# A change to a kernel

A Trainium2 kernel in Tile. Each change is traced through the code before it is run; then its result is given, and at the end why.

## The inputs

From the reference program:

~~~python
D_MODEL = 1024
BATCH = 1
SEQ = 1024
DEPTH = 2
DEC_BATCH = 8
DEC_SEQ = 16
PAST_LEN = 256
CHUNK = 64
HEAD_DIM = 64
N_A_LAYERS = DEPTH // 2
N_B_LAYERS = DEPTH - N_A_LAYERS
N_HEADS_A = 16
N_KV_A = 4
WINDOW = 128
A_BACK = WINDOW // CHUNK
N_HEADS_B = 16
B_BACK = 8
B_REACH = B_BACK * CHUNK
REL_CLIP = 128
N_BUCKETS = 32
T5_MAX_DIST = 128
D_FF = 2816
CONV_W = 3
LN_EPS = 1e-5
DEEPNORM_ALPHA = (2.0 * DEPTH) ** 0.25
DEEPNORM_BETA = (8.0 * DEPTH) ** -0.25
ATTN_SCALE = HEAD_DIM ** -0.5
NEG_INF = -1e30
kernel_name = 'yoco_streaming_swa_chunkband_encoder'
_drawn_inputs = setup_inputs
def setup_inputs(seed: int = 0) -> dict:
    key = jax.random.key(seed)
    ks = jax.random.split(key, 32)
    f32 = jnp.float32
    def nrm(k, shape, s):
        return jax.random.normal(k, shape, f32) * s
    a_rows = min(WINDOW, PAST_LEN)
    b_rows = min(B_REACH, PAST_LEN)
    beta = DEEPNORM_BETA
    return {
        'x_prompt': nrm(ks[0], (BATCH, SEQ, D_MODEL), 1.0),
        'x_sample': nrm(ks[1], (DEC_BATCH, DEC_SEQ, D_MODEL), 1.0),
        'c_prompt': nrm(ks[2], (BATCH, D_MODEL), 1.0),
        'c_sample': nrm(ks[3], (DEC_BATCH, D_MODEL), 1.0),
        'cache_a_k': nrm(ks[4], (N_A_LAYERS, DEC_BATCH, a_rows, N_KV_A, HEAD_DIM), 1.0),
        'cache_a_v': nrm(ks[5], (N_A_LAYERS, DEC_BATCH, a_rows, N_KV_A, HEAD_DIM), 1.0),
        'cache_b_k': nrm(ks[6], (DEC_BATCH, b_rows, N_HEADS_B, HEAD_DIM), 1.0),
        'cache_b_v': nrm(ks[7], (DEC_BATCH, b_rows, N_HEADS_B, HEAD_DIM), 1.0),
        'state_conv': nrm(ks[8], (DEPTH, DEC_BATCH, CONV_W - 1, 2 * D_FF), 1.0),
        'w_ada': nrm(ks[9], (DEPTH, D_MODEL, 6 * D_MODEL), 0.1 * D_MODEL ** -0.5),
        'b_ada': nrm(ks[10], (DEPTH, 6 * D_MODEL), 0.02),
        'ln_g': 1.0 + nrm(ks[11], (DEPTH, 2, D_MODEL), 0.02),
        'ln_b': nrm(ks[12], (DEPTH, 2, D_MODEL), 0.02),
        'w_qkv_a': nrm(ks[13], (N_A_LAYERS, D_MODEL, (N_HEADS_A + 2 * N_KV_A) * HEAD_DIM), D_MODEL ** -0.5),
        'w_o_a': nrm(ks[14], (N_A_LAYERS, N_HEADS_A * HEAD_DIM, D_MODEL), beta * (N_HEADS_A * HEAD_DIM) ** -0.5),
        'sinks_a': nrm(ks[15], (N_A_LAYERS, N_HEADS_A), 0.5),
        't5_table': nrm(ks[16], (N_BUCKETS, N_HEADS_A), 0.5),
        'w_ada_kv': nrm(ks[17], (D_MODEL, 2 * D_MODEL), 0.1 * D_MODEL ** -0.5),
        'b_ada_kv': nrm(ks[18], (2 * D_MODEL,), 0.02),
        'w_kv_b': nrm(ks[19], (D_MODEL, 2 * N_HEADS_B * HEAD_DIM), D_MODEL ** -0.5),
        'w_q_b': nrm(ks[20], (N_B_LAYERS, D_MODEL, N_HEADS_B * HEAD_DIM), D_MODEL ** -0.5),
        'w_o_b': nrm(ks[21], (N_B_LAYERS, N_HEADS_B * HEAD_DIM, D_MODEL), beta * (N_HEADS_B * HEAD_DIM) ** -0.5),
        'relpos_b': nrm(ks[22], (N_B_LAYERS, N_HEADS_B, 2 * REL_CLIP + 1), 0.5),
        'w_up': nrm(ks[23], (DEPTH, D_MODEL, 2 * D_FF), D_MODEL ** -0.5),
        'conv_w': nrm(ks[24], (DEPTH, CONV_W, 2 * D_FF), CONV_W ** -0.5),
        'conv_b': nrm(ks[25], (DEPTH, 2 * D_FF), 0.02),
        'w_down': nrm(ks[26], (DEPTH, D_FF, D_MODEL), beta * D_FF ** -0.5),
    }
def setup_inputs(seed=0):
    import zlib
    import numpy as np
    out = dict(_drawn_inputs(seed))
    spreads = {}
    factors = {'sinks_a': 61.937, 'relpos_b': 3.168, 'conv_b': 6.106, 't5_table': 2.885}
    for name, (base, spread) in spreads.items():
        noise = np.random.default_rng([zlib.crc32(name.encode()), seed]).standard_normal(out[name].shape)
        drawn = base * np.exp(spread * noise) if base else spread * noise
        out[name] = __import__('jax').numpy.asarray(drawn.astype(out[name].dtype))
    for name, factor in factors.items():
        out[name] = (out[name] * factor).astype(out[name].dtype)
    return out
~~~

## The kernel

This version passes the check below. Parts that the changes do not touch are left out, as marked.

~~~python
import math
from contextlib import ExitStack
import numpy as np
import concourse.bass as bass
import concourse.tile as tile
from concourse import mybir
from concourse.masks import make_identity
F32 = mybir.dt.float32
F32R = mybir.dt.float32r
AF = mybir.ActivationFunctionType
ALU = mybir.AluOpType
D = 1024
# ... lines 13 to 15 left out
NFF = 22
BLK = ((0, 384), (384, 384), (768, 384))
ALPHA = 4.0 ** 0.25
SCALE = 0.125
EPS = 1e-5
NP = (10, 6)
SB = ([0, 1, 2, 3], [0, 1, 2, 3])
TB = ([5, 6], [5, 6])
OB = ([7], [7])
LAG = (3, 2)
# ... lines 26 to 36 stand in the diff
for c in range(5):
    QAT[8 * c] = [(c + 1, None)]
    for j, k in enumerate((1, 3, 6)):
        QAT[8 * c + k] = [(c + 1, j)]
QAT.update({40: [(6, None)], 41: [(6, 0)], 43: [(6, 1)], 46: [(6, 2)], 48: [(7, None), (7, 0)], 49: [(7, 1)], 50: [(7, 2)]})
OAT = {51: (0, 1, 2), 52: (3,), 53: (4,), 54: (5,), 55: (6,)}
CAT = {52: 0, 53: 1, 54: 2, 55: 3, 56: 4, 57: 5, 58: 6}
WAT = {52: 0, 54: 1, 56: 3, 59: 2}
ITEMS = [24 + 3 * k for k in range(8)] + [51 + (3 * k) // 2 for k in range(8)]
EL = "p"
VA = (4, 5, 6, 7)
BIG = 1e30
class Ring:
    def __init__(self, items, first=()):
        self.items = items
        self.first = list(first)
        self.i = 0
    def next(self):
        if self.first:
            return self.first.pop(0)
        r = self.items[self.i % len(self.items)]
        self.i += 1
        return r
class Arena:
# ... lines 61 to 67 left out
    def ring(self, k, n):
        return Ring([self.take(n) for _ in range(k)])
# ... lines 70 to 82 left out
class Trunk:
    def __init__(self, ctx, tc, I, O):
        self.tc = tc
        self.nc = tc.nc
        self.I = I
        self.O = O
        nc = self.nc
# ... lines 90 to 106 stand in the diff
        ca = Arena(C)
        self.ident = ca.take(128)
        make_identity(nc, self.ident)
        self.adaT = ca.take(1008)
        self.lnT = ca.take(64)
        self.cT = ca.take(256)
        self.gbr = ca.ring(2, 144)
        self.sink = ca.take(18)
        self.sinkH = self.adaT[:, 992:1008]
        self.st = ca.ring(3, 12)
        self.sm = ca.ring(16, 2)
        self.PS = psp.tile([128, 8, 512], F32, name="PS")
        R = (256, 1024)
        self.kH = [dr.tile([2, R[l], 1024], F32, name=f"kH{l}") for l in range(2)]
        self.kS = [dr.tile([R[l], 128], F32, name=f"kS{l}") for l in range(2)]
        self.vH = [dr.tile([1024, R[l] // 64, 128], F32, name=f"vH{l}") for l in range(2)]
        self.vS = [dr.tile([128, R[l]], F32, name=f"vS{l}") for l in range(2)]
        self.oN = dr.tile([7, 128, 1024], F32, name="oN")
        self.oSD = dr.tile([4, 128, 128], F32, name="oSD")
        self.rD = [dr.tile([16, 1024], F32, name=f"rD{l}") for l in range(2)]
        self.xd = [dr.tile([TOK, D], F32, name=f"xd{i}") for i in range(3)]
# ... lines 128 to 133 stand in the diff
        self.ska = dr.tile([16, 128 * 384], F32, name="ska")
        self.skb = dr.tile([16, 128 * 768], F32, name="skb")
# ... lines 136 to 141 stand in the diff
        nc = self.nc
        if eng == "a":
            nc.scalar.copy(out, in_)
        elif eng == "v":
            nc.vector.tensor_copy(out, in_)
        else:
            nc.gpsimd.tensor_copy(out, in_)
    def eng(self, e):
        return self.nc.vector if e == "v" else self.nc.gpsimd
    def split(self, src, hi, lo, eh, el):
        self.copy(eh, hi, src)
        self.eng(el).tensor_sub(lo, src, hi.bitcast(F32))
    def wload(self, src, eh="a", el="p", dst=None):
        s = self.ws.next()
        self.nc.sync.dma_start(s, src)
        h, l = dst or self.wring.next()
        self.split(s, h, l, eh, el)
        self.step(self.bgrate)
        return h, l
# ... lines 161 to 172 left out
    def drain(self):
        while self.bg:
            for _ in self.bg.pop(0):
                pass
    def ada(self, gi, bank, ring=None):
        nc = self.nc
        ring = ring or self.ws
        ps = self.bank(bank)
        lead = [None] * 4
        for k in range(8):
            for hf in range(2):
                w = ring.next()
                nc.sync.dma_start(w, self.I["adaw"][gi, k, hf])
                for j in range(4):
                    with ExitStack() as es:
                        if lead[j] is not None:
                            es.enter_context(self.tc.issue_after(lead[j]))
                        if j:
                            es.enter_context(self.tc.high_priority())
                            es.enter_context(self.tc.issue_after(first))
                        mm = nc.tensor.matmul(
                            ps[32 * j : 32 * j + 32, hf * 256 : hf * 256 + 256],
                            self.cT[:, k * 32 : k * 32 + 32],
                            w[:, j * 256 : j * 256 + 256],
                            start=k == 0 and hf == 0,
                            stop=k == 7 and hf == 1,
                            tile_position=(0, 32 * j),
                            skip_group_check=True,
                        )
                    first = mm.ins if j == 0 else first
                    lead[j] = lead[j] or mm.ins
                yield
        row = ring.next()
        bsrc = self.I["adab"][gi : gi + 1, :]
        for j in range(4):
            nc.sync.dma_start(
                row[32 * j : 32 * j + 32, 512:1024].rearrange("p (h x) -> p h x", h=2),
# ... lines 210 to 212 left out
        gate = {1: (0, 0), 2: (1, 1), 5: (2, 0), 6: (3, 1)}.get(gi)
        if gate is not None:
            g, hf = gate
# ... lines 216 to 220 left out
        dst = self.adaT[:, gi * 144 : gi * 144 + 144].rearrange("p (h j i r) -> p h i j r", h=2, j=4, i=2)
        src = ps.rearrange("p (h i j r) -> p h i j r", h=2, i=2, j=4)
# ... lines 223 to 225 left out
    def affine(self, gi, v0, ln=None, e="p"):
        E = self.eng(e)
        t = self.gbr.next()
        G, B = t[:, 0:72], t[:, 72:144]
# ... lines 230 to 253 left out
    def mmT(self, w, out, s0, n):
        H = self.H
        i = 0
        for a, p in ((1, 0), (0, 1), (0, 0)):
            for k in range(8):
                mm = self.nc.tensor.matmul(
# ... lines 260 to 263 left out
    def mmX(self, out, t0, ws, kn, n):
        H = self.H
# ... lines 266 to 282 left out
    def kstore(self, l, c, bi, ps, tmp):
# ... lines 284 to 286 left out
        rows = slice(c * 128, c * 128 + 128)
        hl, t = tmp.next()
        m = min(n, 1024 - s0)
        hi, lo = hl[:, 0:m], hl[:, 384 : 384 + m]
# ... lines 291 to 302 left out
    def vproj(self, l, qs, banks, tmp, cut=NT):
        ws = [[self.wload(self.I[("wv0", "wv1")[l]][q, i]) for i in range(2)] for q in qs]
# ... lines 305 to 308 left out
    def vtile(self, l, q, t, w, banks, tmp):
        nc = self.nc
        o0 = (896, 512)[l]
        cs = slice(q * 256, q * 256 + 256)
        ps = self.bank(banks.next())
# ... lines 314 to 330 left out
    def attention(self, l, wk):
        nc, I = self.nc, self.I
# ... lines 333 to 347 left out
        x2 = Arena(self.X2)
# ... lines 349 to 375 left out
        E = self.ska if l == 0 else self.skb
# ... lines 377 to 397 left out
        self.wring = Ring(self.wslots[0:2])
# ... lines 399 to 556 left out
        def normalise(c, a, h):
            r = slice(64 * a, 64 * a + 64)
            q = slice(h * 512, h * 512 + 512)
            src = self.rD[l][2 * c + a : 2 * c + a + 1, q]
            st = nc.sync.dma_start(rb[r, :], bass.AP(src.tensor, src.offset, [[0, 64], [1, 512]]))
            self.lastdma = st.ins
            last = (c, a, h) == (7, 1, 1)
# ... lines 564 to 574 left out
        def ocast(c):
            hi, lo = oview(c)
# ... lines 577 to 607 left out
        def item_scores(x):
# ... lines 609 to 621 left out
            sm = self.sm.next()
# ... lines 623 to 653 left out
        def item_out(x):
# ... lines 655 to 672 left out
            elif l or s == 7:
                src = so if l else self.so
# ... lines 675 to 683 left out
        for c in range(8):
            for a in range(2):
                head = Head()
                head.c, head.a = c, a
                for h in range(2):
                    half = Half(c, a, h)
                    halves.append(half)
                    work += [Pair(head, g, half) for g in (2 * h, 2 * h + 1)]
        def finish(k):
            x = halves[k]
            values(x)
            if x.h:
# ... lines 696 to 698 left out
                elif l == 0 and c == 3:
# ... lines 700 to 708 left out
        items = [item(p, s) for p in range(2) for s in range(8)]
        self.wo = {}
        steps = []
        for i, x in enumerate(work):
# ... lines 713 to 716 left out
            for c, bi in QAT.get(i, ()) if l == 0 or i > 1 else ():
                if bi is None:
# ... lines 719 to 726 left out
            if not self.bg and len(sbk.items) == 4:
                sbk.items = [0, 1, 2, 3, 4]
            for _ in range(ITEMS.count(i)):
                steps += items.pop(0)
            for _ in range(min(len(steps), 1 + (len(steps) > 4) + (len(steps) > 8))):
# ... lines 732 to 738 left out
        assert not items
        for f in steps:
            f()
        sums(halves[-1])
        weigh(halves[-1])
        for k in range((len(work) - 2 - lag) // 2 + 1, len(halves)):
            finish(k)
    def kv(self, hmring):
# ... lines 747 to 753 stand in the diff
                return body[p][:, 0:1728].rearrange("p (k n) -> p k n", k=3)[:, ks, NB[n][2] : NB[n][3]]
            x = self.wslots[1][p][:, 512 : 512 + m] if n else body[p][:, 1728 : 1728 + m]
            return x.unsqueeze(1)
        T1S = F[:, 6180:8484].rearrange("p (k t i) -> p k t i", k=4, i=64)
        TT = self.tviews() + [T1]
        p1s = [F[:, 8484:8804], F[:, 8804:9060]]
        hl = [F[:, o : o + 1024].bitcast(F32R) for o in (9060, 10084)]
        hv, vv = Ring(hl), Ring([F[:, o : o + 512] for o in (11108, 11620)])
        X2 = self.X2
        last = self.wslots[2:4] + [(X2[:, o : o + 1024], X2[:, o + 1024 : o + 2048]) for o in (0, 2048)]
        def vload(ch, slots):
            return [self.wload(I["wv1"][ch, j], el="v", dst=d) for j, d in enumerate(slots)]
        def vtile(ch, t, w, bank):
            ps = self.bank(bank)
            self.mmX(ps, t * 128, w, 2, 512)
            ts = slice(t * 128, t * 128 + 128)
            if t < 8:
# ... lines 771 to 773 left out
                nc.scalar.copy(h4[:, :, 0, :], p3)
# ... lines 775 to 777 left out
                )
            if t >= 4:
                v = vv.next()
                cs = slice(ch * 512, ch * 512 + 512)
                nc.scalar.copy(v, ps)
                nc.sync.dma_start(O["vb"][t * 128 - 512 : t * 128 - 384, cs], v)
# ... lines 784 to 791 stand in the diff
        self.tsums(raws, order, T1S, TT)
        def kout(c, u):
            rows = slice(c * 128, c * 128 + 128)
            hi, lo = hl
            nc.scalar.copy(hi, u[:, 2:1026])
            nc.vector.tensor_sub(lo, u[:, 2:1026], hi.bitcast(F32))
            for x, t in enumerate((hi, lo)):
                nc.sync.dma_start(self.kH[1][x, rows, :], t.bitcast(F32))
            nc.sync.dma_start(O["kb"][rows, :], u[:, 514:1154])
            nc.sync.dma_start(self.kS[1][rows, :], u[:, 1026:1154])
        sub = Ring(self.subslots(self.wslots[0:2]).items[0:3])
        narrow = self.ws
        wide = Ring(narrow.items + [F[:, o : o + 1024] for o in (3876, 4900)])
        for m in range(4):
# ... lines 806 to 812 left out
            self.products(sa, sg, ua, ug, S, p1s, sub, TT, after, {0: "first", 3: "last"}.get(m))
            kout(2 * m, ua)
        self.ws = Ring(narrow.items + [F[:, o : o + 1024] for o in (6180, 11108)])
        w = vload(1, last)
        self.ws = narrow
        banks = Ring([6, 7, 0, 1, 2, 3, 4, 5])
        for t in range(NT):
            vtile(1, t, w, banks.next())
        self.load_hm(hmring, self.affine(4, (8, 9), 1))
    def load_hm(self, ring, aff):
        nc = self.nc
        G, B = aff
        for t in range(NT):
            s = ring.next()
            nc.sync.dma_start(s, self.hmD[t])
            s3 = s.rearrange("p (c t) -> p c t", t=128)
            if t < 8:
                for c in range(8):
                    nc.scalar.activation(s3[:, c, :], s3[:, c, :], AF.Identity, bias=B[:, c, 0:1], scale=G[:, c, 0:1])
            else:
                self.sample_affine(s3, s3, G, B, 0, 8, "v")
            sl = slice(t * 128, t * 128 + 128)
            self.split(s3, self.H[:, 0, :, sl], self.H[:, 1, :, sl], "a", "v")
    def ln_region(self):
        fa = Arena(self.F)
# ... lines 838 to 840 left out
        self.yg = y.ring(2, 384)
        self.at = y.ring(2, 384)
        for k in ("hf", "xr", "tmp"):
            setattr(self, k, fa.take(1024))
        self.E = fa.take(704)
        self.cw = fa.take(176)
        self.uo = [fa.take(198) for _ in range(2)]
        for k in ("gateS", "gateP", "lng", "lnb"):
            setattr(self, k, fa.take(1024))
        y = fa.take(1152)
        self.ya = Ring([y[:, i * 384 : i * 384 + 384] for i in range(3)])
        self.zt = fa.take(1024)
        assert fa.o <= self.NF, fa.o
    def ln_consts(self, l, i):
        self.ln_gates(l, i)
        self.ln_rows(l, i)
    def ln_gates(self, l, i):
        nc = self.nc
        g = self.gd[2 * l + i]
        nc.sync.dma_start(self.gateP, bass.AP(g.tensor, g.offset, [[0, 128], [1, D]]))
        nc.sync.dma_start(self.gateS, bass.AP(g.tensor, g.offset + D, [[D, 8], [0, 16], [1, D]]))
    def ln_rows(self, l, i):
        nc = self.nc
        ln = (2 * l + i) * 2
        for t, k in ((self.lng, ln), (self.lnb, ln + 1)):
            s = self.I["ln"][k : k + 1, :]
            nc.sync.dma_start(t, bass.AP(s.tensor, s.offset, [[0, 128], [1, D]]))
# ... lines 868 to 886 left out
    def norm_last(self, t, x, s, ydst, junk):
        nc = self.nc
        nc.vector.tensor_scalar_mul(s, s, -1.0 / D)
        rr, mm = self.sm.next(), self.sm.next()
        v, r, m = rr[:, 0:1], rr[:, 1:2], mm[:, 0:1]
        nc.scalar.activation(junk, x, AF.Square, bias=s, accum_out=v)
        nc.vector.tensor_scalar(v, v, 1.0 / D, EPS, op0=ALU.mult, op1=ALU.add)
        self.rsqrt(r, v)
        if t in VT:
            nc.vector.scalar_tensor_tensor(x, x, s, self.lng, op0=ALU.add, op1=ALU.mult)
            nc.vector.scalar_tensor_tensor(x, x, r, self.lnb, op0=ALU.mult, op1=ALU.add)
        else:
            nc.vector.tensor_mul(m, s, r)
            nc.scalar.activation(x, x, AF.Identity, bias=m, scale=r)
            nc.gpsimd.tensor_mul(x, x, self.lng)
            nc.vector.tensor_add(x, x, self.lnb)
        nc.sync.dma_start(ydst[t * 128 : t * 128 + 128, :], x)
    def norm_tail(self, t, x, xdst, aff, save, tb, eh, er, xrr, hfr, el="v", va=(), hdst=None):
        nc = self.nc
        mean, r = self.stats(x)
        nc.vector.tensor_scalar(x, x, mean, r, op0=ALU.subtract, op1=ALU.mult)
        sl = slice(t * 128, t * 128 + 128)
        if aff is not None:
            G, B = aff
            if save:
                zt = self.zt
            h3 = hfr.next().rearrange("p (c t) -> p c t", t=128)
            for hf in range(2):
                ps = self.bank(tb.next())
                for c in range(4):
                    nc.tensor.transpose(
                        ps[:, c * 128 : c * 128 + 128], x[:, (hf * 4 + c) * 128 : (hf * 4 + c) * 128 + 128], self.ident
                    )
                if t < 8:
                    for c in range(4):
                        cc = hf * 4 + c
                        src = ps[:, c * 128 : c * 128 + 128]
                        if cc in va:
                            nc.vector.tensor_scalar(
                                h3[:, cc, :], src, G[:, cc, 0:1], B[:, cc, 0:1], op0=ALU.mult, op1=ALU.add
                            )
                        else:
                            nc.scalar.activation(h3[:, cc, :], src, AF.Identity, bias=B[:, cc, 0:1], scale=G[:, cc, 0:1])
                else:
                    self.sample_affine(h3[:, hf * 4 : hf * 4 + 4, :], ps.rearrange("p (c t) -> p c t", t=128), G, B, hf * 4, 4, "v")
                if save:
                    nc.scalar.copy(zt[:, hf * 512 : hf * 512 + 512], ps)
            self.split(h3, self.H[:, 0, :, sl], self.H[:, 1, :, sl], eh, el)
            if hdst is not None:
                nc.sync.dma_start(hdst[t].rearrange("p (c t) -> p c t", t=128), h3)
            if save:
                nc.sync.dma_start(self.hmD[t], zt)
        xr = xrr.next() if xrr else x
        self.eng(er[0]).tensor_mul(xr, x, self.lng)
        self.eng(er[1]).tensor_add(xr, xr, self.lnb)
        nc.sync.dma_start(xdst[sl, :], xr)
    def sample_affine(self, dst, src, G, B, c0, nc_, e):
        E = self.eng(e)
# ... lines 945 to 951 left out
    def residual(self, t, xsrc, ring=None):
        x = (ring or self.xring).next()
        self.nc.sync.dma_start(x, xsrc[t * 128 : t * 128 + 128, :])
        return x
    def woload(self, l, i):
        X1, X2 = self.X1, self.X2
# ... lines 958 to 962 left out
    def out_proj(self, l, xsrc, xdst, aff):
        nc, I, H = self.nc, self.I, self.H
        w = [self.wo[i] if i in self.wo else self.woload(l, i) for i in range(8)]
        w0, w1 = w[0:4], w[4:8]
        self.wring = Ring(self.wslots[3:4] + self.wslots[0:3])
# ... lines 968 to 971 left out
        tb = Ring([4, 5, 6, 7])
        hfr = Ring([self.hf, self.zt])
        order = (8, 0, 1, 2, 3, 4, 5, 6, 7)
# ... lines 975 to 980 left out
        for t in order:
# ... lines 982 to 985 left out
            gate = self.gateP if t < 8 else self.gateS
            for hf in range(2):
                cs = slice(hf * 512, hf * 512 + 512)
# ... lines 989 to 991 left out
    def tsums(self, ring, order, T1S, TT):
        nc = self.nc
        E = nc.vector if len(TT) == 4 else nc.gpsimd
        for t in order:
# ... lines 996 to 998 left out
            b11, b12, b21, b22 = s4[:, 0:4, 0], s4[:, 0:4, 1], s4[:, 4:8, 0], s4[:, 4:8, 1]
# ... lines 1000 to 1007 left out
            if len(TT) == 4:
                n = t // 5
                c = slice(64 * t - 320 * n, 64 * t - 320 * n + 64)
                for ks in (slice(0, 3), slice(3, 4)):
                    hi, lo = (TT[3](p, ks, n)[:, :, c] for p in range(2))
# ... lines 1013 to 1016 left out
    def tviews(self):
        X1, X2 = self.X1, self.X2
        TT = [(X1[:, 0:2304], X1[:, 2304:4608]), (X1[:, 4608:6912], X1[:, 6912:9216]), (X2[:, 0:2304], X2[:, 2304:4608])]
        return [[x.rearrange("p (k n) -> p k n", k=4) for x in t] for t in TT]
    def products(self, sa, sg, ua, ug, S, p1s, sub, TT, after, when=None):
# ... lines 1022 to 1035 left out
        a11, a12, a21, a22 = sa[:, 0:512], sa[:, 512:1024], sg[:, 0:512], sg[:, 512:1024]
        E = nc.gpsimd
# ... lines 1038 to 1041 left out
        def read(d, a, ps, n):
# ... lines 1043 to 1045 left out
            if a is None:
                nc.scalar.copy(d, v(ps))
            else:
                nc.vector.tensor_add(d, v(ps), a if len(a.shape) == 3 else v(a))
        def evict(q, ps, n):
            p1 = p1s[n]
            a0, a1, g0, g1 = (halves(u, h, n) for u in (ua, ug) for h in range(2))
            early = when == "first"
            if q == 11:
                nc.scalar.copy(p1, ps[:, 0 : NB[n][3] - NB[n][2]])
            elif q == 21:
                read(a0, None, ps, n)
            elif q == 22:
                d = a1 if not early else p1
                read(a1, d, ps, n)
            elif q == 2:
                d = a1 if early else p1
                read(a1, d, ps, n)
            elif q == 3:
                read(g1, p1, ps, n)
            elif q == 4:
                read(g0, p1, ps, n)
            else:
                read(g1, g1, ps, n)
                if early:
                    read(a1, a1, ps, n)
        src = {11: a11, 2: S2, 21: a12, 3: S3, 1: S1, 4: a22, 22: a21}
        group = {11: 0, 21: 0, 2: 1, 3: 1, 4: 1, 1: 2, 22: 2}
        order = {None: (11, 2, 21, 3, 1, 4, 22), "first": (11, 21, 22, 2, 3, 1, 4), "last": (11, 2, 3, 1, 4, 21, 22)}[when]
        for i, q in enumerate(order):
            w = sub.next()
            self.split(src[q], *w, "a", "v")
            x = operand(q)
            start = q in (11, 2, 1) or (q == 22 and when == "first")
            for n in range(2):
                m = NB[n][3] - NB[n][2]
                ps = self.bank(2 * group[q] + n)
                c = 0
                for a, p in ((1, 0), (0, 1), (0, 0)):
                    for k in range(4):
                        self.pairmm = nc.tensor.matmul(
# ... lines 1087 to 1091 left out
                            skip_group_check=True,
                        ).ins
                        c += 1
                evict(q, ps, n)
            after(i, q)
    def subslots(self, ws):
        return Ring([tuple(w[i][:, h * 512 : h * 512 + 512] for i in range(2)) for w in ws for h in range(2)])
    def ffn(self, l, xsrc, xdst, affs):
        nc, I, O, H, F = self.nc, self.I, self.O, self.H, self.F
        nc.sync.dma_start(self.cw, I["cw"][l])
        cw = self.cw.rearrange("p (c w) -> p c w", w=4)
        E4 = self.E.rearrange("p (c s q) -> p c s q", c=44, s=8)
        st = F[:, 10492 : 10492 + 704]
        nc.sync.dma_start(st, I["sc"][l])
        s4 = st.rearrange("p (c s q) -> p c s q", c=44, s=8)
        t1 = F[:, 11196 : 11196 + 352].rearrange("p (c s) -> p c s", s=8)
        def wb(i):
            return cw[:, :, i : i + 1].to_broadcast([128, 44, 8])
        g = nc.gpsimd
        g.tensor_mul(E4[:, :, :, 0], s4[:, :, :, 0], wb(0))
# ... lines 1112 to 1118 stand in the diff
        T1S = F[:, 2706 : 2706 + 2304].rearrange("p (k t i) -> p k t i", k=4, i=64)
        TT = self.tviews()
        wide = Ring(self.ws.items + [F[:, 11644:12668], F[:, 8700:9724]])
        narrow = self.ws
        ub = Ring([0, 1, 2, 3, 6, 7])
        UB = ((0, 384), (380, 388), (764, 388))
        def tapper(cc):
            def tap(o, u, i):
                nc.vector.scalar_tensor_tensor(o, u, cw[:, cc, i : i + 1], o, op0=ALU.mult, op1=ALU.add)
# ... lines 1128 to 1134 left out
        def rows(j, gg, src):
            uo = self.uo[gg].rearrange("p (j s r) -> p j s r", s=9, r=2)
            nc.scalar.copy(uo[:, j % 11], src.rearrange("p (s q) -> p s q", q=16)[:, :, 0:2])
            if j % 11 == 10:
                nc.sync.dma_start(O["conv"][l, gg, j // 11], self.uo[gg])
        def conv_block(ps, j, gg, bi, y):
# ... lines 1141 to 1143 left out
            nc.scalar.activation(
                y, ps[:, off : off + 384], AF.Identity, bias=cw[:, cc, 3:4], scale=cw[:, cc, 2:3]
# ... lines 1146 to 1149 left out
            elif bi == 1:
                tap(y, ps[:, 3:387], 1)
                tap(y, ps[:, 2:386], 0)
            else:
# ... lines 1154 to 1156 left out
                rows(j, gg, ps[:, 258:402])
        def conv_row(u, j, gg, y):
            cc = j + 22 * gg
            tap = tapper(cc)
            nc.scalar.activation(y, u[:, 2:1154], AF.Identity, bias=cw[:, cc, 3:4], scale=cw[:, cc, 2:3])
            tap(y[:, 0:1024], u[:, 1:1025], 1)
            tap(y[:, 0:1024], u[:, 0:1024], 0)
            samples(y[:, 1024:1152], u[:, 1026:1154], cc, tap)
            rows(j, gg, u[:, 1024:1168])
# ... lines 1166 to 1174 stand in the diff
                    ps = self.bank(ub.next())
# ... lines 1176 to 1182 stand in the diff
            nc.sync.dma_start(sg, I["wup"][l, j + 22])
            ua, ug = us.next(), us.next()
            y = []
# ... lines 1186 to 1200 stand in the diff
        self.tsums(Ring([F[:, 1536:2560], F[:, 8700:9724], F[:, 11644:12668]]), (0, 1, 2, 3, 4, 8, 5, 6, 7), T1S, TT)
        for u in us.items:
            nc.gpsimd.memset(u[:, 0:2], 0.0)
        for j in range(NPL, NFF):
            spair(j)
            if l == 0 and j == 2:
                self.tables_b(self.ws.next())
            if l == 0 and 3 <= j < 19:
                with self.tc.issue_after(self.pairmm):
# ... lines 1210 to 1312 stand in the diff
        f = self.F[:, 8192:9216]
        nc.sync.dma_start(f[0:32, 0:384], I["onehot"])
        nc.sync.dma_start(f[0:32, 384:400], I["t5"])
        ps = self.bank(6)
        nc.tensor.matmul(ps[0:16, 0:384], f[0:32, 384:400], f[0:32, 0:384], start=True, stop=True)
        nc.vector.tensor_scalar_mul(f[0:16, 400:784], ps[0:16, 0:384], -1.0)
        nc.sync.dma_start(self.ea, f[0:16, 400:784])
    def tables_b(self, t):
        nc, I = self.nc, self.I
# ... lines 1322 to 1326 left out
    def skew_b(self, h):
        src = self.eb[h : h + 1, :]
        self.nc.sync.dma_start(
            self.skb[h : h + 1, :].rearrange("h (q w) -> h q w", w=768),
            bass.AP(src.tensor, src.offset, [[768, 1], [0, 128], [1, 768]]),
        )
    def skew(self, l):
        e, sk, w = ((self.ea, self.ska, 384), (self.eb, self.skb, 768))[l]
        src = e[0:1, :]
        self.nc.sync.dma_start(
            sk.rearrange("h (q w) -> h q w", w=w), bass.AP(src.tensor, src.offset, [[w, 16], [0, 128], [1, w]])
        )
    def load(self, dst, src):
        self.tc.keep_in_program_order(self.nc.sync.dma_start(dst, src))
    def ada_half(self, h, bank, ring, row, t):
        nc = self.nc
        ps = self.bank(bank)
        for k in range(8):
            w = ring.next()
# ... lines 1346 to 1356 left out
        with self.tc.high_priority():
            nc.vector.tensor_add(row[:, 0:256], ps[:, 0:256], row[:, 256:512])
            for i in range(2):
                nc.tensor.transpose(ps[:, i * 128 : i * 128 + 128], row[:, i * 128 : i * 128 + 128], self.ident)
            dst = self.adaT[:, 0:144].rearrange("p (w h c i r) -> p h i w c r", w=2, h=2, c=2, i=2)
            src = ps[:, 0:256].rearrange("p (i w c r) -> p i w c r", i=2, w=2, c=2)
            for i in range(2):
                nc.vector.tensor_copy(dst[:, h, i], src[:, i, :, :, 0:9])
            c = slice(36 * h, 36 * h + 36)
            nc.vector.tensor_scalar_add(t[:, c], self.adaT[:, 72 + 36 * h : 72 + 36 * h + 36], 1.0)
            nc.vector.tensor_copy(t[:, 72 + 36 * h : 72 + 36 * h + 36], self.adaT[:, c])
    def first_h(self, t, x3, bi, h):
        nc = self.nc
        G, B = (t[:, o : o + 72].rearrange("p (c r) -> p c r", r=9) for o in (0, 72))
# ... lines 1371 to 1373 left out
        if n > m:
            xm = x3[:, c0 : c0 + 4, m:n]
            self.sample_affine(xm, xm, G, B, c0, 4, "p")
        for c in range(c0, c0 + 4):
            nc.scalar.activation(x3[:, c, 0:m], x3[:, c, 0:m], AF.Identity, bias=B[:, c, 0:1], scale=G[:, c, 0:1])
            self.split(x3[:, c, :], self.H[:, 0, c, s0 : s0 + n], self.H[:, 1, c, s0 : s0 + n], "v", "v")
    def opening(self):
        nc, I = self.nc, self.I
        ct = self.F[:, 12288:12544]
        nc.sync.dma_start(ct, I["cT"])
        row = [self.F[:, 10240 + 512 * h : 10752 + 512 * h] for h in range(2)]
        ring = Ring([self.F[:, i * 1024 : i * 1024 + 1024] for i in range(10)])
# ... lines 1386 to 1389 left out
        nc.scalar.activation(c3, s3, AF.Exp, scale=-1.0)
# ... lines 1391 to 1434 left out
    def build(self):
        nc, I, O = self.nc, self.I, self.O
# ... lines 1437 to 1442 left out
        aff = self.affine(0, (3, 4), 0)
# ... lines 1444 to 1469 left out
def layout(x):
# ... lines 1471 to 1473 left out
    rows = np.concatenate([g["x_prompt"][0], g["x_sample"].reshape(128, D)], 0)
# ... lines 1475 to 1545 left out
def kernel(**inputs):
# ... lines 1547 to 1551 left out
    I = {
# ... lines 1553 to 1555 left out
    O = {k: nc.dram_tensor(f"out_{k}_dram", s, F32, kind="ExternalOutput").ap() for k, s in OUTS.items()}
# ... lines 1557 to 1560 left out
~~~

## The check

Each version is built for the chip and then run in the instruction-level simulator with its race detector on. The run must end, and the outputs must be finite and agree with the reference within bounds. A version can fail by a data race, a semaphore race, a deadlock, NaN or inf, wrong values, a read of memory that it has not written, or a refusal by the build. The simulator fills memory that was never written with NaN and refuses most reads of bytes that still belong to an earlier tile. Tile gives a tile its slot at its first write; tiles of one tag take their slots in the order in which the code first writes them, while other ready work may be reordered; a deadlock over slots is found when the kernel is built.

## Change 1, to the kernel above

~~~diff
--- before.py
+++ after.py
@@ -26,11 +26,10 @@
 VT = (0, 3, 6, 7)
 NB = ((0, 5, 0, 320), (5, 9, 320, 576))
 LV = ((0, 1, 2, 8, 3, 4, 5, 6, 7), (0, 1, 2, 6, 7, 8, 3, 4, 5))
-GR = ((0, 1, 2), (6, 7, 8), (3, 4, 5))
-GB = ((6, 7, 0, 1, 2, 3), (4, 5, 6, 7, 0, 1), (2, 3, 4, 5, 6, 7))
-TBG = ((2, 3), (0, 1), (0, 1))
+NK = NFF // 2
 NPL = 2
 KEEP = (4, 6)
+TAILS = ({2: 8, 6: 0, 10: 1}, {3: 2, 7: 3})
 BGA = 0.6
 BGF = 1.3
 QAT = {}
@@ -90,17 +89,20 @@
         mem = ctx.enter_context(tc.tile_pool(name="mem", bufs=1))
         psp = ctx.enter_context(tc.tile_pool(name="psp", bufs=1, space=bass.MemoryType.PSUM))
         dr = ctx.enter_context(tc.tile_pool(name="dr", bufs=1, space=bass.MemoryType.DRAM))
+        self.x2p = ctx.enter_context(tc.tile_pool(name="x2p", bufs=1))
+        self.w0p = ctx.enter_context(tc.tile_pool(name="w0p", bufs=1))
         self.x1p = ctx.enter_context(tc.tile_pool(name="x1p", bufs=1))
         self.H = mem.tile([128, 2, 8, TOK], F32R, name="H")
-        NW = 4
+        NW = 3
         wh = mem.tile([128, NW, 1024], F32R, name="wh")
         wl = mem.tile([128, NW, 1024], F32R, name="wl")
         ws = mem.tile([128, 2, 1024], F32, name="ws")
-        self.wslots = [(wh[:, i], wl[:, i]) for i in range(NW)]
+        self.wslots = [None] + [(wh[:, i], wl[:, i]) for i in range(NW)]
         self.w2 = (wh, wl)
+        self.take_w0(F32R)
         self.wring = Ring(self.wslots)
         self.ws = Ring([ws[:, i] for i in range(2)])
-        self.X2 = mem.tile([128, 4608], F32R, name="X2")
+        self.X2 = self.x2p.tile([128, 4608], F32R, name="x2r", tag="x2")
         self.NF = 12672
         self.F = mem.tile([128, self.NF], F32, name="F")
         C = mem.tile([128, 1830], F32, name="C")
@@ -128,6 +130,8 @@
         self.hmD = dr.tile([NT, 128, 1024], F32, name="hmD")
         self.hD = dr.tile([NT, 128, 1024], F32, name="hD")
         self.actD = dr.tile([NFF, 128, TOK], F32, name="actD")
+        self.actS = dr.tile([NK, 2, 128, 1024], F32, name="actS")
+        self.wT = [dr.tile([NK, 2, 128, 1024], F32, name=f"wT{l}") for l in range(2)]
         self.gd = dr.tile([4, 9, D], F32, name="gd")
         self.ea = dr.tile([16, 384], F32, name="ea")
         self.eb = dr.tile([16, 768], F32, name="eb")
@@ -136,6 +140,11 @@
         self.bg = []
         self.bgacc = 0
         self.items = []
+    def take_w0(self, dt):
+        t = self.w0p.tile([128, 2048], dt, name="w0r" if dt == F32R else "w0f", tag="w0")
+        self.w0 = (t[:, 0:1024], t[:, 1024:2048])
+        if dt == F32R:
+            self.wslots[0] = self.w0
     def bank(self, i):
         return self.PS[:, i]
     def copy(self, eng, out, in_):
@@ -747,7 +756,7 @@
         nc, I, O, H, F = self.nc, self.I, self.O, self.H, self.F
         S = [F[:, o : o + 512] for o in (0, 512, 1024)]
         us = Ring([F[:, o : o + 1170] for o in (1536, 2706)])
-        body = [self.w2[a][:, 2:4].rearrange("p s c -> p (s c)") for a in range(2)]
+        body = [self.w2[a][:, 1:3].rearrange("p s c -> p (s c)") for a in range(2)]
         def T1(p, ks, n):
             m = NB[n][3] - NB[n][2]
             if ks.start < 3:
@@ -784,8 +793,8 @@
                 if t == 8:
                     nc.sync.dma_start(self.vS[1][:, cs], v)
         w = vload(0, self.wslots)
-        banks = Ring([2, 3, 4, 5, 6, 7])
-        order = (0, 1, 2, 6, 7, 8, 3, 4, 5)
+        banks = Ring([5, 6, 7, 0, 1, 2])
+        order = (0, 1, 2, 3, 8, 4, 5, 6, 7)
         raws = Ring([F[:, o : o + 1024] for o in (1536, 2560, 3876, 4900)])
         for t in order:
             vtile(0, t, w, banks.next())
@@ -1112,7 +1121,8 @@
         g.tensor_mul(t1, s4[:, :, :, 1], wb(1))
         g.tensor_add(E4[:, :, :, 0], E4[:, :, :, 0], t1)
         g.tensor_mul(E4[:, :, :, 1], s4[:, :, :, 1], wb(0))
-        ys = Ring([F[:, o : o + 1152] for o in (10492, 6396, 7548)])
+        yact = F[:, 10492:11644]
+        ygate = [F[:, o : o + 1152] for o in (6396, 7548)]
         us = Ring([F[:, o : o + 1170] for o in (1536, 2706, 3876)])
         S1, S2, S3 = [F[:, o : o + 512] for o in (0, 512, 1024)]
         p1s = [F[:, 9724:10044], F[:, 10044:10300]]
@@ -1166,9 +1176,35 @@
         def gated(j, ya, yg):
             nc.scalar.activation(yg, yg, AF.Gelu_apprx_tanh)
             nc.gpsimd.tensor_mul(yg, yg, ya)
-            nc.sync.dma_start(self.actD[j], yg)
+            if j % 2:
+                nc.sync.dma_start(self.actD[j], yg)
+                self.pend.append(j // 2)
+            else:
+                for r in (slice(0, 512), slice(1024, 1152)):
+                    nc.sync.dma_start(self.actD[j][:, r], yg[:, r])
+        def act_sums():
+            for m in self.pend:
+                a11, a21 = ygate[0][:, 0:512], ygate[0][:, 512:1024]
+                a12, a22 = ygate[1][:, 0:512], ygate[1][:, 512:1024]
+                nc.gpsimd.tensor_add(a22, a21, a22)
+                nc.gpsimd.tensor_sub(a21, a11, a21)
+                nc.gpsimd.tensor_sub(a11, a22, a11)
+                nc.gpsimd.tensor_sub(a12, a12, a11)
+                for i in range(2):
+                    nc.sync.dma_start(self.actS[m, i], ygate[i][:, 0:1024])
+            self.pend = []
+        def weight_sums(m):
+            b11, b12, b21, b22 = (t[:, o : o + 512] for t in self.w0 for o in (0, 512))
+            for i in range(2):
+                nc.sync.dma_start(self.w0[i], I["wdn"][l, 2 * m + i])
+            nc.gpsimd.tensor_sub(b11, b12, b11)
+            nc.gpsimd.tensor_sub(b12, b22, b12)
+            nc.gpsimd.tensor_sub(b22, b22, b11)
+            nc.gpsimd.tensor_sub(b21, b22, b21)
+            for i in range(2):
+                nc.sync.dma_start(self.wT[l][m, i], self.w0[i])
         def plain(j):
-            y = [ys.next(), ys.next()]
+            y = [yact, ygate[j % 2]]
             for gg in range(2):
                 w = self.wload(I["wup"][l, j + 22 * gg])
                 for bi, (s0, n) in enumerate(UB):
@@ -1176,7 +1212,7 @@
                     self.mmT(w, ps, s0, n)
                     conv_block(ps, j, gg, bi, y[gg][:, bi * 384 : bi * 384 + 384])
             gated(j, *y)
-        sub = self.subslots(self.wslots)
+        sub = self.subslots(self.wslots[1:4])
         def spair(j):
             sa, sg = self.ws.next(), self.ws.next()
             nc.sync.dma_start(sa, I["wup"][l, j])
@@ -1186,15 +1222,22 @@
             def after(i, q):
                 if i % 2 == 0:
                     self.step(1)
+                if i == 1:
+                    act_sums()
+                if i == 2 and j in wsum:
+                    weight_sums(wsum.index(j))
                 if q == 4:
-                    y.append(ys.next())
+                    y.append(ygate[j % 2])
                     conv_row(ug, j, 1, y[0])
             self.products(sa, sg, ua, ug, (S1, S2, S3), p1s, sub, TT, after, "first" if j == NPL else None)
-            ya = ys.next()
+            ya = yact
             conv_row(ua, j, 0, ya)
             gated(j, ya, y[0])
+        self.pend = []
+        wsum = [2, 3] + list(range(4, NFF - 1, 2))
         for j in range(NPL):
             plain(j)
+        self.take_w0(F32)
         self.ws = wide
         if l == 0:
             self.bg = [self.ada(g, 7, wide) for g in (3, 4, 5, 6)]
@@ -1210,103 +1253,174 @@
                     self.skew_b(j - 3)
         self.drain()
         self.ws = narrow
-        self.down(l, xsrc, xdst, affs)
-    def down(self, l, xsrc, xdst, affs):
-        nc, I, F = self.nc, self.I, self.F
-        z = Ring([F[:, o : o + 1024] for o in (1152, 2176, 3200)])
-        self.hf = F[:, 4224:5248]
-        self.zt = F[:, 5248:6272]
+        self.down(l, xsrc, xdst, affs, act_sums)
+    def down(self, l, xsrc, xdst, affs, act_sums):
+        nc, I, F, H = self.nc, self.I, self.F, self.H
+        ws = self.wslots
+        def quad(x):
+            return [x[:, i * 512 : i * 512 + 512] for i in range(4)]
+        X2 = self.x2p.tile([128, 4608], F32, name="x2f", tag="x2")
+        q5, u4 = quad(F[:, 0:2048]), quad(F[:, 2048:4096])
+        c11, p1 = quad(X2[:, 0:2048]), quad(X2[:, 2048:4096])
+        cs = [self.w0[0][:, o : o + 512] for o in (0, 512)]
+        self.hf = F[:, 5120:6144]
         self.gateS, self.gateP = F[:, 6272:7296], F[:, 7296:8320]
-        xr = Ring([F[:, o : o + 1024] for o in ((8320, 9344) if l else (8320,))])
-        spare = F[:, 9344:10368]
+        xr, self.zt = Ring([F[:, 8320:9344]]), F[:, 9344:10368]
         self.lng, self.lnb = F[:, 10368:11392], F[:, 11392:12416]
         narrow = self.ws
-        slots = narrow.items + [F[:, 0:1024]]
-        self.ws = Ring(slots + [self.hf if l else spare], slots + [F[:, 11644:12668], F[:, 8700:9724]])
-        acts = Ring([(self.X1[:, i * 768 : i * 768 + 384], self.X1[:, i * 768 + 384 : i * 768 + 768]) for i in range(6)])
-        ws = self.wslots
-        order = [ws[2], ws[3], ws[0], ws[1]] + [tuple(self.X1[:, o + 1024 * a : o + 1024 * a + 1024] for a in range(2)) for o in (4608, 6656)]
-        if l == 0:
-            order += [(self.X2[:, o : o + 1024], self.X2[:, o + 1024 : o + 2048]) for o in (0, 2048)]
-        else:
-            order += [tuple(self.H[:, a, 0:8, :].rearrange("p c t -> p (c t)")[:, i * 1024 : i * 1024 + 1024] for a in range(2)) for i in range(6)]
-        self.wring = Ring(order)
-        hfr, hfe, zts = Ring([self.hf]), Ring([self.hf, F[:, 0:1024]]), Ring([self.zt, spare])
-        aff = None
-        def fetch(j, t0):
-            w = self.wload(I["wdn"][l, j])
-            hi, lo = acts.next()
+        z = Ring([F[:, 4096:5120]] + narrow.items[0 : 1 + l])
+        raws = [w[:, i * 512 : i * 512 + 512] for w in [self.w0[1]] + narrow.items for i in range(2)]
+        early = Ring(raws + [F[:, o : o + 512] for o in (0, 512, 1024)])
+        late = Ring(raws)
+        subs = self.subslots(ws[1:4])
+        X1 = self.X1
+        acts = Ring([(X1[:, o : o + 640], X1[:, o + 640 : o + 1280]) for o in range(0, 8960, 1280)])
+        hfr = Ring([self.hf])
+        wdn, wT, actD, actS = I["wdn"][l], self.wT[l], self.actD, self.actS
+        lo_half, hi_half = slice(0, 512), slice(512, 1024)
+        def weight(src, ring=None):
+            hi, lo = subs.next()
+            raw = ring.next() if ring else lo.bitcast(F32)
+            nc.sync.dma_start(raw, src)
+            self.split(raw, hi, lo, "a", "v")
+            return hi, lo
+        def act(src, sample=None):
+            n = 512 if sample is None else 640
+            hi, lo = (t[:, 0:n] for t in acts.next())
             raw = lo.bitcast(F32)
-            nc.sync.dma_start(raw, self.actD[j][:, t0 * 128 : t0 * 128 + 384])
-            self.copy("a", hi, raw)
-            nc.vector.tensor_sub(lo, raw, hi.bitcast(F32))
-            return w, (hi, lo)
-        def mm(j, w, a, gi, i):
-            for hf in range(2):
-                ps = self.bank(GB[gi][2 * i + hf])
-                for c, (p, q) in enumerate(((1, 0), (0, 1), (0, 0))):
-                    self.downmm = nc.tensor.matmul(
-                        ps,
-                        a[p][:, i * 128 : i * 128 + 128],
-                        w[q][:, hf * 512 : hf * 512 + 512],
-                        start=j == 0 and c == 0,
-                        stop=j == NFF - 1 and c == 2,
-                    ).ins
-        def evict(t, gi, i):
+            nc.sync.dma_start(raw[:, 0:512], src)
+            if sample is not None:
+                nc.sync.dma_start(raw[:, 512:640], sample)
+            self.split(raw, hi, lo, "a", "v")
+            return hi, lo
+        def mm(ps, a, i, w, first, last):
+            for c, (p, q) in enumerate(((1, 0), (0, 1), (0, 0))):
+                self.downmm = nc.tensor.matmul(
+                    ps,
+                    a[p][:, i * 128 : i * 128 + 128],
+                    w[q],
+                    start=first and c == 0,
+                    stop=last and c == 2,
+                    skip_group_check=True,
+                ).ins
+        def prompt(j, n):
+            return actD[j][:, n]
+        def sample(j):
+            return actD[j][:, 1024:1152]
+        def fetch(q, m):
+            e, o = 2 * m, 2 * m + 1
+            w2 = None
+            if q == 1:
+                a, w = act(prompt(e, lo_half), sample(e)), weight(wdn[e][:, lo_half], early)
+            elif q == 2:
+                a, w = act(prompt(o, lo_half), sample(o)), weight(wdn[o][:, lo_half], early)
+            elif q == 5:
+                a, w = act(actS[m, 1][:, hi_half]), weight(wT[m, 0][:, lo_half])
+            elif q == 6:
+                a, w = act(actS[m, 0][:, lo_half], sample(e)), weight(wT[m, 1][:, hi_half])
+                w2 = weight(wdn[e][:, hi_half], late)
+            elif q == 3:
+                a, w = act(actS[m, 1][:, lo_half], sample(o)), weight(wdn[o][:, hi_half], late)
+            elif q == 7:
+                a, w = act(actS[m, 0][:, hi_half]), weight(wT[m, 0][:, hi_half])
+            else:
+                a, w = act(prompt(o, hi_half)), weight(wT[m, 1][:, lo_half])
+            return a, w, w2 or w
+        def product(q, banks, bs=None, new=True, keep=0, hook=None):
+            for m in range(NK - keep):
+                a, w, w2 = fetch(q, m)
+                for i in range(4):
+                    mm(self.bank(banks[i]), a, i, w, new and m == 0, m == NK - 1)
+                if bs is not None:
+                    mm(self.bank(bs), a, 4, w2, q in (1, 6) and m == 0, q in (2, 3) and m == NK - 1)
+                if hook:
+                    hook(m)
+        def gate(dst, src, t, hf):
+            g = (self.gateP if t < 8 else self.gateS)[:, hf * 512 : hf * 512 + 512]
+            nc.vector.tensor_mul(dst, src, g)
+        def tail(t):
+            if t == 8:
+                parts = cs
+            elif t < 4:
+                parts = [c11[t], p1[t]]
+                gate(p1[t], p1[t], t, 1)
+            else:
+                parts = [q5[t - 4], u4[t - 4]]
             row = z.next()
-            gate = self.gateP if t < 8 else self.gateS
+            x = self.residual(t, xsrc, xr)
+            sm = self.sm.next()
+            if l:
+                nc.scalar.mul(x, x, ALPHA)
             for hf in range(2):
                 n = slice(hf * 512, hf * 512 + 512)
-                nc.vector.tensor_mul(row[:, n], self.bank(GB[gi][2 * i + hf]), gate[:, n])
-            return row
-        def tail(t, gi, row):
-            x = self.residual(t, xsrc, xr)
-            if l == 0:
-                nc.vector.scalar_tensor_tensor(row, x, ALPHA, row, op0=ALU.mult, op1=ALU.add)
-                if gi == 2:
-                    self.zt = zts.next()
-                self.norm_tail(t, row, xdst, aff, True, Ring(TBG[gi]), "a", "vv", None, (hfr, hfr, hfe)[gi], EL, VA, self.hD)
-                return
-            sm = self.sm.next()
-            nc.scalar.mul(x, x, ALPHA)
-            for hf in range(2):
-                n = slice(hf * 512, hf * 512 + 512)
-                nc.vector.tensor_tensor_reduce(
-                    out=row[:, n],
-                    in0=x[:, n],
-                    in1=row[:, n],
-                    scale=1.0,
-                    scalar=sm[:, 0:1] if hf else 0.0,
-                    op0=ALU.add,
-                    op1=ALU.add,
-                    accum_out=sm[:, hf : hf + 1],
-                )
-            self.norm_last(t, row, sm[:, 1:2], xdst, self.zt)
-        for gi, g in enumerate(GR):
-            keep = KEEP[l] if gi == 2 else 0
-            for j in range(NFF - keep):
-                w, a = fetch(j, g[0])
-                for i in range(3):
-                    mm(j, w, a, gi, i)
-                if gi == 0 and j == 8:
-                    with self.tc.issue_after(self.downmm):
-                        self.ln_gates(l, 1)
-                        self.ln_rows(l, 1)
-            if gi == 0:
-                aff = affs()
-            kept = [(j, *fetch(j, g[0])) for j in range(NFF - keep, NFF)]
-            rows = []
-            for i, t in enumerate(g):
-                for j, w, a in kept:
-                    mm(j, w, a, gi, i)
-                if kept:
-                    tail(t, gi, evict(t, gi, i))
+                if l:
+                    nc.vector.tensor_tensor_reduce(
+                        out=row[:, n],
+                        in0=x[:, n],
+                        in1=parts[hf],
+                        scale=1.0,
+                        scalar=sm[:, 0:1] if hf else 0.0,
+                        op0=ALU.add,
+                        op1=ALU.add,
+                        accum_out=sm[:, hf : hf + 1],
+                    )
                 else:
-                    rows.append(evict(t, gi, i))
-            for t, row in zip(g, rows):
-                tail(t, gi, row)
+                    nc.vector.scalar_tensor_tensor(row[:, n], x[:, n], ALPHA, parts[hf], op0=ALU.mult, op1=ALU.add)
+            if l:
+                self.norm_last(t, row, sm[:, 1:2], xdst, self.zt)
+            else:
+                tb = Ring([3, 4]) if 4 <= t < 8 else Ring([5, 6])
+                self.norm_tail(t, row, xdst, aff, True, tb, "a", "vv", None, hfr, EL, VA, self.hD)
+        A, B = (0, 1, 2, 3), (5, 6, 7, 0)
+        def start(m):
+            if m == 2:
+                act_sums()
+            if m == 6:
+                with self.tc.issue_after(self.downmm):
+                    self.ln_gates(l, 1)
+                    self.ln_rows(l, 1)
+        product(1, A, 4, hook=start)
+        aff = affs()
+        for i in range(4):
+            nc.scalar.copy(p1[i], self.bank(A[i]))
+        product(2, A, 4, new=False)
+        for i in range(4):
+            gate(c11[i], self.bank(A[i]), i, 0)
+        gate(cs[0], self.bank(4), 8, 0)
+        product(5, B)
+        for i in range(4):
+            nc.scalar.copy(q5[i], self.bank(B[i]))
+        product(6, B, 4, new=False)
+        for i in range(4):
+            nc.vector.tensor_add(u4[i], self.bank(B[i]), p1[i])
+        product(3, B, 4, new=False)
+        for i in range(4):
+            nc.vector.tensor_add(p1[i], self.bank(B[i]), p1[i])
+        gate(cs[1], self.bank(4), 8, 1)
+        def tails(k):
+            def hook(m):
+                if m in TAILS[k]:
+                    tail(TAILS[k][m])
+            return hook
+        C, E = (1, 2, 3, 4), (7, 0, 1, 2)
+        product(7, C, hook=tails(0))
+        for i in range(4):
+            nc.vector.tensor_add(u4[i], self.bank(C[i]), u4[i])
+            nc.vector.tensor_sub(q5[i], u4[i], q5[i])
+            gate(u4[i], u4[i], 4 + i, 1)
+        keep = KEEP[l]
+        product(4, E, keep=keep, hook=tails(1))
+        kept = [(m, fetch(4, m)) for m in range(NK - keep, NK)]
+        for i in range(4):
+            for m, (a, w, _) in kept:
+                mm(self.bank(E[i]), a, i, w, False, m == NK - 1)
+            nc.vector.tensor_sub(q5[i], q5[i], self.bank(E[i]))
+            gate(q5[i], q5[i], 4 + i, 0)
+            tail(4 + i)
         self.ws = narrow
         if not l:
+            self.X2 = self.x2p.tile([128, 4608], F32R, name="x2r", tag="x2")
+            self.take_w0(F32R)
             self.wring = Ring(ws)
     def tables(self):
         nc, I = self.nc, self.I
~~~

### Trace

1. The hunks in order.
   - Constants: `GR`, `GB`, `TBG` go; `NK = 11` and `TAILS` come; `KEEP = (4, 6)` stays.
   - Pools: `x2p` and `w0p`, one buffer each. `NW` goes 4 to 3, slot 0 becomes a tile of tag "w0", and X2 becomes a tile of tag "x2".
   - DRAM tiles `actS` and `wT`; new method `take_w0`.
   - `kv`: `body` takes `[:, 1:3]`; banks and `order` change.
   - `ffn`: `ys` becomes `yact` and `ygate`. `gated` stores part of even rows. `act_sums` and `weight_sums` are added; `sub` is `wslots[1:4]`.
   - `down` is rewritten as seven products with `tail` called from hooks.

2. Space and slot numbering. Four slot pairs took 4 x 2 x 4096 = 32768 bytes per partition. Now three pairs take 24576 and w0 takes 8192, the same sum; X2 keeps its 18432. `wslots` is w0 followed by wh/wl 0..2, so slots 2 and 3 are wh[:, 1:3]. `body` names exactly those, and `self.wslots[1]` is wh[:, 0], disjoint from them. No growth.

3. Can a stale handle to slot 0 or X2 be used? `self.take_w0(F32)` comes after `plain`. From there to the end of `down`, the weight slots come from `self.wslots[1:4]`. At the end of layer 0, `take_w0(F32R)` sets `self.wslots[0]` in the same list that `ws` names, then `Ring(ws)` is built. `tviews` and `kv` fetch `self.X2` afresh. The first write of x2f is the copy into `p1[0]`, after product 1, when every read of the old X2 stands earlier in the code. No slot cycle appears.

4. Is `ygate` overwritten before its sums? Rows 0 and 1 fill ygate[0] and ygate[1] and pend = [0]. In `spair(2)`, `act_sums` runs at i == 1, while q == 4 in the "first" order is i = 6, where ygate[0] is rewritten. For j = 4 the default order puts q == 4 at i = 5, again later. Row 21 leaves pend = [10], taken at m == 2 of product 1. `ln_gates`, which covers columns 6272 to 8320, comes at m == 6. This closes.

5. Which columns of `actD` exist? Even rows store 0:512 and 1024:1152, odd rows everything. `fetch` reads `prompt(e, lo_half)`, `prompt(o, ...)`, `sample(e)` and `sample(o)`. The high half of an even row is never asked for. `wsum` is [2, 3, 4, 6, 8, 10, 12, 14, 16, 18, 20], eleven entries, so wT[0..10] is complete.

6. The algebra. `act_sums` leaves a22 = S1 = A21+A22, a21 = S3 = A11-A21, a11 = S2 = S1-A11, a12 = S4 = A12-S2. Thus actS[m,0] = (S2, S3) and actS[m,1] = (S4, S1). The weights give wT[m,0] = (T1, T3) and wT[m,1] = (T4, T2), with T1 = B12-B11, T3 = B22-B12, T2 = B22-T1 and T4 = T2-B21. The fetches pair S1 with T1, S2 with T2, S4 with B22, S3 with T3, and A22 with T4. `u4` = P5+P6+P1; `p1` then becomes P1+P5+P6+P3 = C12. Product 7 makes u4 = C22, q5 = u4-P5, and subtracting P4 gives C21. The sums are right.

7. PSUM groups. Product 2 goes on in banks 0..3 with `new=False`, with no start flag after a read. The PSUM page of the Trainium skill allows a synchronised read of a partial sum and says the stop flag changes nothing, so accumulation continues. The sample group in bank 4 starts at q 1 and q 6 only. B = 5, 6, 7, 0 avoids it. C = 1..4 starts after `gate(cs[1], self.bank(4), ...)`. The tail transposes during product 7 use 5 and 6, and E = 7, 0, 1, 2 leaves 3 and 4 for tiles 4 to 7. Disjoint banks.

8. Ring contents. `early` includes F 0:1536 for products 1 and 2; q5 is first written after product 5. `cs` is w0[0], and the raws use w0[1]. For layer 1, six kept weights fill the six entries of `subs`, and six kept acts fit the seven of `acts`. `z` takes narrow items only after `late` has done its work. No live entry is overwritten.

9. Does every tile get its `tail`? Product 7 has keep = 0, so m runs 0..10 and `{2: 8, 6: 0, 10: 1}` calls tiles 8, 0 and 1. Product 4 is `product(4, E, keep=keep, hook=tails(1))`, with loop `for m in range(NK - keep)` and the hook inside it.
   - Layer 0: keep = 4, m = 0..6. Entry 3 gives tail(2); entry 7 is never reached.
   - Layer 1: keep = 6, m = 0..4. Entry 3 gives tail(2); entry 7 is again never reached.
   The kept loop calls no hook, only `tail(4 + i)` for tiles 4..7. Nothing else in `down` calls `tail(3)`.

10. What does that leave unwritten? The `tail` of tile 3 in layer 0 is what stores `xdst` rows 384:512, `hD[3]` and `hmD[3]`, and what splits into H columns 384:512. H keeps the older finite values there, so `kv` first computes wrong but finite keys and values. At its end, `load_hm` runs `for t in range(NT)` and issues `nc.sync.dma_start(s, self.hmD[t])`. At t = 3 that reads DRAM for which the printed code has no other writer: the only visible store to hmD is under `if save:` in `norm_tail`. The `save` argument in `out_proj` is in left-out lines. Final output rows 384:512 in layer 1 have no store from `tail` either.

11. Could the missing tile be covered by some other path? `c11[3]` and `p1[3]` are computed, but only `tail` turns them into a row and a DMA. Hidden lines of `build` might rewrite xd, but nothing printed produces tile 3's normalised result, so this does not close.

12. Weighing. The slot changes, algebra, PSUM banks and stores of even rows close. The missed hook entry m = 7 is certain on every schedule and in both layers. It is met first as a read of never-written DRAM rows (hmD[3], then the layer-0 x rows) before the outputs are compared. The same fault could be reported as the NaN it brings, or as wrong values if a hidden writer fills those rows. The forecast is a failure by reading memory that was never written.

Verdict before the run: it reads memory that it has not written, or goes out of bounds (chance of passing: 3 in 100).

### Result

The version produced NaN or inf.

~~~text
NonfiniteError: hmD_100 has 131072 nan elements, 100%
~~~

## Trying a fix

Steps 9 and 10 found this fault: tile 3 never gets its `tail`, so `hmD[3]` stays NaN. The 131072 elements of the message are one 128 by 1024 tile of `hmD`. `TAILS` has to give `tail(3)` an m that both layers reach, at most 4.

~~~diff
--- before.py
+++ after.py
@@ -30,5 +30,5 @@
 NPL = 2
 KEEP = (4, 6)
-TAILS = ({2: 8, 6: 0, 10: 1}, {3: 2, 7: 3})
+TAILS = ({2: 8, 6: 0, 10: 1}, {2: 2, 4: 3})
 BGA = 0.6
 BGF = 1.3
~~~

Product 4 runs m = 0..6 in layer 0 and m = 0..4 in layer 1, so entries 2 and 4 are reached in both and every tile gets one `tail`. Tiles 2 and 3 transpose in banks 5 and 6, outside 7, 0, 1 and 2. No space is added. The remaining risk lies in layer 1 and the value comparison, which the NaN hid, and in left-out users of the renumbered slots; the printed algebra and ring orders close, so a pass is likely. Chance of passing: 88 in 100.

The patched version passed the check.

The run confirms that both layers now reach keys 2 and 4 in the simulator; the patched version was not run on a chip. This is a cure: the work that was missing is done, and no order is added. Nothing of the change is given up; tiles 2 and 3 only come at other m, 2 and 4 in place of 3 and 7. Lowering `KEEP` to `(3, 3)` would also have let the loop reach key 7.

## Why change 1 failed

The rule comes from the code: a tile's tail that hangs on a key in `TAILS` runs only if the loop of its product reaches that key, after keep is taken off `NK`. Before the change no such table stood there: `down` walked the tiles of each group in `GR` and called `tail` for each, whatever `KEEP` was.

A chip would be harmed too (not run): `load_hm` would take whatever DRAM held, and `tail` would store no layer 1 rows 384:512.

The trace in hindsight. Step 9 decided it, and step 10 carried it to the tensor in the message.

Step 12 put first "a read of never-written DRAM rows", and said the fault might instead be "reported as the NaN it brings". The latter is how it was reported, by a check for non-finite elements on hmD.

Step 10 left open whether hidden lines of `out_proj` write that slice; step 11 spoke of hidden lines of `build` only for xd, which the message does not settle. The NaN in a full slice of hmD settles that no hidden line wrote that slice before the read. The patched version clears the risks of steps 2 to 8 in the simulator only.

To carry over. When work is hung on loop indices by a table, compare each key with the last index the loop reaches after any `keep` is taken off, for every layer. Then check that each tile's tail is called once.
